# Transformer block: RMS norm, three-branch attention, gated MLP, merge, output norm

A Trainium2 kernel in Tile, and a series of changes to it. Each change is traced through the code, then its result is given.

The kernel normalises 512 rows of `x`, transposes them into `act_h` and `act_l` as a high and a low part, and runs the products with `w_in`, `w_up_a`, `w_up_b`, `w_out`, `w_ple` and `w_ple_gate` through one generator, `gemm()`, as a list of jobs with three matmuls per product. Those weights stream by DMA into three `raw` slots and are split by ScalarE and VectorE into `hi` and `lo`; PSUM has four tags "g", "s", "t" and "o" with two banks each. The attention, compression, spatial gating and output code calls `fill(n)` and `finish(name)` to interleave job units with its own matmuls, softmax steps and transposes. Deferred work waits as callables in `background`. `tc.manual_schedule()` keeps the issue order of the code, Tile places the waits, and pools opened and closed in phases share SBUF.

## The inputs

The reference program's inputs, by name, type and shape:

~~~text
x: float32 [1, 512, 2048]
p: float32 [1, 1, 512, 256]
norm_g: float32 [1, 2048]
w_in: float32 [1, 2048, 10800]
cmp_pe_k: float32 [1, 32, 64]
cmp_w1_k: float32 [1, 32, 64, 64]
cmp_w2_k: float32 [1, 64, 64]
cmp_pe_v: float32 [1, 32, 64]
cmp_w1_v: float32 [1, 32, 64, 64]
cmp_w2_v: float32 [1, 64, 64]
ln_v_g: float32 [1, 1024]
ln_v_b: float32 [1, 1024]
sgu_w: float32 [1, 8, 128, 128]
sgu_b: float32 [1, 8, 128]
w_up_a: float32 [1, 1024, 2048]
w_up_b: float32 [1, 1024, 2048]
w_out: float32 [1, 2048, 2048]
w_ple: float32 [1, 256, 2048]
w_ple_gate: float32 [1, 2048, 2048]
final_g: float32 [2048]
~~~

## The kernel

This version passes the check below.

~~~python
import math
from collections import deque
from contextlib import ExitStack
import numpy as np
import concourse.bass as bass
import concourse.tile as tile
from concourse import mybir
from concourse._compat import with_exitstack
from concourse.masks import make_identity
F32 = mybir.dt.float32
F32R = mybir.dt.float32r
AF = mybir.ActivationFunctionType
ALU = mybir.AluOpType
AX = mybir.AxisListType
PSUM = bass.MemoryType.PSUM
P = 128
S = 512
D = 2048
TT = S // P
KT = D // P
HEADS = 16
GROUPS = 4
HD = 64
NCMP = 32
EPS = 1e-6
MASKED = -3.0e32
C_Q, C_KV, C_G, C_ZA, C_UV, C_ZB, C_M = 0, 1024, 2560, 2608, 3632, 5680, 6704
SLOPE = [float(v) for v in np.power(
    np.float32(2.0), -8.0 * np.arange(1, HEADS + 1, dtype=np.float32) / HEADS).astype(np.float32)]
class Job:
    def __init__(self, name, kind, w, c0, cols, kt, act, evac, banks=None):
        self.name, self.kind, self.w, self.c0, self.cols, self.kt = name, kind, w, c0, cols, kt
        self.act, self.evac, self.banks = act, evac, banks
        self.per_sub = max(1, 512 // cols)
        self.per_load = 2 * self.per_sub
@with_exitstack
def kernel_body(ctx: ExitStack, tc: tile.TileContext, x, p, norm_g, w_in,
                      pe_k, w1_k, w2_k, pe_v, w1_v, w2_v, ln_g, ln_b, sgu_w, sgu_b,
                      w_up_a, w_up_b, w_out, w_ple, w_ple_gate, final_g, out):
    nc = tc.nc
    x, out = x[0], out[0]
    p = p[0, 0]
    norm_g, w_in, ln_g, ln_b, sgu_w, sgu_b = norm_g[0], w_in[0], ln_g[0], ln_b[0], sgu_w[0], sgu_b[0]
    pe_k, w1_k, w2_k, pe_v, w1_v, w2_v = pe_k[0], w1_k[0], w2_k[0], pe_v[0], w1_v[0], w2_v[0]
    w_up_a, w_up_b, w_out, w_ple, w_ple_gate = w_up_a[0], w_up_b[0], w_out[0], w_ple[0], w_ple_gate[0]
    ctx.enter_context(tc.manual_schedule())
    const = ctx.enter_context(tc.tile_pool(name="const", bufs=1))
    stream = ctx.enter_context(tc.tile_pool(name="stream", bufs=3))
    acts = ctx.enter_context(tc.tile_pool(name="acts", bufs=1))
    psum = ctx.enter_context(tc.tile_pool(name="psum", bufs=2, space=PSUM))
    def bank(kind, name):
        return psum.tile([P, 512], F32, tag=kind, name=name)
    ident = const.tile([P, P], F32, name="ident")
    make_identity(nc, ident)
    eps_t = const.tile([P, 1], F32, name="eps_t")
    nc.gpsimd.memset(eps_t, EPS)
    ph_act = ExitStack()
    actp = ph_act.enter_context(tc.tile_pool(name="actp", bufs=1, side="right"))
    act_h = actp.tile([P, KT, S], F32R, name="act_h")
    act_l = actp.tile([P, KT, S], F32R, name="act_l")
    ob_h = acts.tile([P, 8, S], F32R, name="ob_h")
    ob_l = acts.tile([P, 8, S], F32R, name="ob_l")
    def split(hi, lo, src, scale=None):
        if scale is None:
            nc.scalar.copy(hi, src)
            nc.vector.tensor_tensor(out=lo, in0=src, in1=hi.bitcast(F32), op=ALU.subtract)
        else:
            nc.scalar.mul(hi, src, scale)
            nc.vector.scalar_tensor_tensor(out=lo, in0=src, scalar=scale, in1=hi.bitcast(F32),
                                           op0=ALU.mult, op1=ALU.subtract)
    jobs, subs, loads = [], [], []
    background = deque()
    def add_job(job):
        first = 0
        while first < job.kt:
            n = min(job.per_load, job.kt - first)
            loads.append((job, first, n))
            for k in range(first, first + n, job.per_sub):
                subs.append((job, k, min(job.per_sub, first + n - k), len(loads) - 1))
            first += n
        jobs.append(job)
    raw, parts = {}, {}
    state = {"loads": 0, "subs": 0}
    def load_to(i):
        while state["loads"] <= min(i, len(loads) - 1):
            job, k0, n = loads[state["loads"]]
            t = stream.tile([P, n, job.cols], F32, tag="raw", name="raw")
            nc.sync.dma_start(t, job.w[k0 * P:(k0 + n) * P, job.c0:job.c0 + job.cols]
                              .rearrange("(k p) c -> p k c", p=P))
            raw[state["loads"]] = (t, k0)
            state["loads"] += 1
    def split_to(i):
        while state["subs"] <= min(i, len(subs) - 1):
            job, k, n, li = subs[state["subs"]]
            load_to(li + 2)
            t, k0 = raw[li]
            hi = stream.tile([P, n, job.cols], F32R, tag="hi", name="hi")
            lo = stream.tile([P, n, job.cols], F32R, tag="lo", name="lo")
            split(hi, lo, t[:, k - k0:k - k0 + n])
            parts[state["subs"]] = (hi, lo)
            state["subs"] += 1
    done = set()
    def gemm():
        si = 0
        for job in jobs:
            if job.kind == "T":
                ps = bank("g", "ps_" + job.name)
            else:
                ps = [bank(b, f"ps_{job.name}{t}") for t, b in enumerate(job.banks)]
            k = 0
            while k < job.kt:
                split_to(si + 2)
                for _ in range(2):
                    if background:
                        background.popleft()()
                n = subs[si][2]
                hi, lo = parts.pop(si)
                for j in range(n):
                    ah, al = job.act(k)
                    st, sp = k == 0, k == job.kt - 1
                    if job.kind == "T":
                        nc.tensor.matmul(ps, hi[:, j], ah, start=st, stop=False)
                        nc.tensor.matmul(ps, hi[:, j], al, start=False, stop=False)
                        nc.tensor.matmul(ps, lo[:, j], ah, start=False, stop=sp)
                        yield
                    else:
                        for t in range(TT):
                            o, sl = ps[t][:, :job.cols], slice(t * P, t * P + P)
                            nc.tensor.matmul(o, ah[:, sl], hi[:, j], start=st, stop=False)
                            nc.tensor.matmul(o, ah[:, sl], lo[:, j], start=False, stop=False)
                            nc.tensor.matmul(o, al[:, sl], hi[:, j], start=False, stop=sp)
                            if t < TT - 1:
                                yield
                        if not sp:
                            yield
                    k += 1
                si += 1
            job.evac(ps)
            done.add(job.name)
            yield
    run = None
    def fill(n):
        for _ in range(n):
            if next(run, None) is None and False:
                return
    def finish(name):
        while name not in done:
            next(run)
    ph_ab = ExitStack()
    mid = ph_ab.enter_context(tc.tile_pool(name="mid", bufs=1))
    ph_o = ExitStack()
    orow = ph_o.enter_context(tc.tile_pool(name="orow", bufs=1, side="right"))
    def h_act(k):
        return act_h[:, k], act_l[:, k]
    vt = mid.tile([P, 2, TT, GROUPS, 2 * HD], F32R, name="vt")
    gates = mid.tile([P, TT, 48], F32, name="gates")
    kc_h = mid.tile([P, GROUPS, NCMP], F32R, name="kc_h")
    kc_l = mid.tile([P, GROUPS, NCMP], F32R, name="kc_l")
    vc = mid.tile([P, GROUPS, HD], F32, name="vc")
    def kk(b, g):
        return g * 2 + b
    def evac_k(b, a):
        def f(ps):
            g0, g1 = kk(b, 2 * a), kk(b, 2 * a + 1)
            lo_r, up_r = slice(0, 64), slice(64, 128)
            for dst, srow, g in ((lo_r, lo_r, g0), (up_r, up_r, g1), (up_r, lo_r, g0), (lo_r, up_r, g1)):
                nc.scalar.copy(ob_h[dst, g], ps[srow])
            for dst, srow, g in ((lo_r, lo_r, g0), (up_r, up_r, g1), (up_r, lo_r, g0), (lo_r, up_r, g1)):
                nc.vector.tensor_tensor(out=ob_l[dst, g], in0=ps[srow], in1=ob_h[srow, g].bitcast(F32),
                                        op=ALU.subtract)
        return f
    def evac_v(b):
        def f(ps):
            for t in range(TT):
                src = ps[t][:, :256].rearrange("p (g d) -> p g d", g=GROUPS)
                split(vt[:, b, t, :, 0:HD], vt[:, b, t, :, HD:], src)
                if b == 1:
                    nc.scalar.activation(gates[:, t], ps[t][:, 256:304], AF.Tanh, scale=0.5)
                    nc.vector.tensor_scalar(out=gates[:, t], in0=gates[:, t], scalar1=1.0, scalar2=0.5,
                                            op0=ALU.add, op1=ALU.mult)
        return f
    qs = {}
    def evac_q(ft):
        def f(ps):
            for hh in range(2):
                h = 2 * ft + hh
                sc = 0.125 / SLOPE[h]
                q = mid.tile([P, S], F32R, tag="qs", name=f"qs{h}", bufs=6)
                a = slice(64 * hh, 64 * hh + 64)
                b = slice(64 - 64 * hh, 128 - 64 * hh)
                nc.scalar.mul(q[a], ps[a], sc)
                nc.vector.scalar_tensor_tensor(out=q[b], in0=ps[a], scalar=sc, in1=q[a].bitcast(F32),
                                               op0=ALU.mult, op1=ALU.subtract)
                qs[h] = q
        return f
    o32 = orow.tile([P, 8, S], F32, name="o32")
    half_done = set()
    tmp_pool = {}
    def put_o(ft, sl, t):
        if (ft, sl.start) in half_done:
            nc.vector.tensor_tensor(out=o32[:, ft, sl], in0=o32[:, ft, sl], in1=t, op=ALU.mult)
        else:
            nc.vector.tensor_copy(o32[:, ft, sl], t)
            half_done.add((ft, sl.start))
    def evac_za(ft):
        def f(ps):
            t = tmp_pool["p"].tile([P, S], F32, tag="zt", name="zt", bufs=tmp_pool["n"])
            nc.scalar.activation(t, ps, AF.Tanh, scale=0.5)
            for sl in (slice(256, 512), slice(0, 256)):
                if (ft, sl.start) in half_done:
                    nc.vector.scalar_tensor_tensor(out=t[:, sl], in0=t[:, sl], scalar=1.0, in1=ps[:, sl],
                                                   op0=ALU.add, op1=ALU.mult)
                    put_o(ft, sl, t[:, sl])
                else:
                    nc.vector.scalar_tensor_tensor(out=o32[:, ft, sl], in0=t[:, sl], scalar=1.0, in1=ps[:, sl],
                                                   op0=ALU.add, op1=ALU.mult)
                    half_done.add((ft, sl.start))
        return f
    xs, ys = ("g", "g", "s", "s"), ("t", "t", "o", "o")
    tok = {}
    def evac_c(which, a):
        def f(ps):
            t = tok[which]
            g0, g1 = 2 * a, 2 * a + 1
            nc.scalar.copy(t[0:64, g0, 1:513], ps[0:64])
            nc.vector.tensor_copy(t[64:128, g1, 0:512], ps[64:128])
            nc.scalar.copy(t[64:128, g0, 0:512], ps[0:64])
            nc.vector.tensor_copy(t[0:64, g1, 1:513], ps[64:128])
        return f
    for a in range(2):
        add_job(Job(f"kc{a}", "T", w_in, C_KV + 128 * a, 128, KT, h_act, evac_c("k", a)))
    for a in range(2):
        add_job(Job(f"vc{a}", "T", w_in, C_KV + 256 + 128 * a, 128, KT, h_act, evac_c("v", a)))
    for b, c in ((0, 512), (1, 1024)):
        for a in range(2):
            add_job(Job(f"k{b}{a}", "T", w_in, C_KV + c + 128 * a, 128, KT, h_act, evac_k(b, a)))
    add_job(Job("vs", "N", w_in, C_KV + 768, 256, KT, h_act, evac_v(0), xs))
    add_job(Job("vw", "N", w_in, C_KV + 1280, 304, KT, h_act, evac_v(1), ys))
    def q_job(ft):
        add_job(Job(f"q{ft}", "T", w_in, C_Q + 128 * ft, 128, KT, h_act, evac_q(ft)))
    def z_job(ft):
        add_job(Job(f"za{ft}", "T", w_in, C_ZA + 128 * ft, 128, KT, h_act, evac_za(ft)))
    for s in "q0 q1 z0 q2 q3 z1 q4 z2 q5 z3 q6 q7 z4 z5 z6 z7".split():
        (q_job if s[0] == "q" else z_job)(int(s[1]))
    phase_b_units = 16 * 14
    c_tiles = {}
    def evac_vn(c):
        def f(ps):
            vn, st = c_tiles["vn"], c_tiles["st"]
            for t in range(TT):
                nc.scalar.activation(vn[:, t, 512 * c:512 * c + 512], ps[t], AF.Gelu_apprx_tanh)
                nc.vector.bn_stats(st[:, t, c], vn[:, t, 512 * c:512 * c + 512])
        return f
    def evac_u(ft):
        def f(ps):
            nc.scalar.activation(c_tiles["uz"][:, ft], ps, AF.Gelu_apprx_tanh)
        return f
    def evac_zb(ft):
        def f(ps):
            uz = c_tiles["uz"]
            t = tmp_pool["p"].tile([P, S], F32, tag="zt", name="zt", bufs=tmp_pool["n"])
            nc.scalar.activation(t, ps, AF.Tanh, scale=0.5)
            nc.vector.scalar_tensor_tensor(out=t, in0=t, scalar=1.0, in1=ps, op0=ALU.add, op1=ALU.mult)
            nc.vector.tensor_tensor(out=t, in0=t, in1=uz[:, ft], op=ALU.mult)
            split(ob_h[:, ft], ob_l[:, ft], t, 0.5)
        return f
    for c in range(2):
        add_job(Job(f"vn{c}", "N", w_in, C_UV + 1024 + 512 * c, 512, KT, h_act, evac_vn(c), (xs, ys)[c]))
    for ft in range(8):
        add_job(Job(f"u{ft}", "T", w_in, C_UV + 128 * ft, 128, KT, h_act, evac_u(ft)))
    for ft in range(8):
        add_job(Job(f"zb{ft}", "T", w_in, C_ZB + 128 * ft, 128, KT, h_act, evac_zb(ft)))
    oa = {}
    def oa_act(k):
        return oa["h"][:, k], oa["l"][:, k]
    def ob_act(k):
        return ob_h[:, k], ob_l[:, k]
    merge_tiles = {}
    def evac_gate(f, n):
        def e(ps):
            t = tmp_pool["p"].tile([P, S], F32, tag=f"sig{n}", name=f"sig{n}")
            nc.scalar.activation(t, ps, AF.Tanh, scale=0.5)
            merge_tiles[n] = t
            if f == KT - 1 and n == 1:
                for i in range(KT - 1):
                    background.append(merged_split(i))
        return e
    split_done = set()
    def merged_split(f):
        def e():
            split(act_h[:, f], act_l[:, f], merge_tiles["m"][:, f], 0.5)
            split_done.add(f)
            if len(split_done) == KT:
                for tt in range(TT):
                    nc.gpsimd.dma_start(x2[:, tt], x[tt * P:tt * P + P])
        return e
    def evac_up(f, n):
        def e(ps):
            t = merge_tiles[n]
            nc.vector.scalar_tensor_tensor(out=t, in0=t, scalar=1.0, in1=ps, op0=ALU.add, op1=ALU.mult)
            if n == 1:
                nc.gpsimd.tensor_tensor(out=merge_tiles["m"][:, f], in0=merge_tiles[0], in1=t, op=ALU.add)
                if f == KT - 1:
                    background.append(merged_split(f))
        return e
    for f in range(KT):
        add_job(Job(f"ma{f}", "T", w_in, C_M + 128 * f, 128, KT, h_act, evac_gate(f, 0)))
        add_job(Job(f"mb{f}", "T", w_in, C_M + D + 128 * f, 128, KT, h_act, evac_gate(f, 1)))
        add_job(Job(f"ua{f}", "T", w_up_a, 128 * f, 128, 8, oa_act, evac_up(f, 0)))
        add_job(Job(f"ub{f}", "T", w_up_b, 128 * f, 128, 8, ob_act, evac_up(f, 1)))
    def merged_act(k):
        while k not in split_done:
            background.popleft()()
        return act_h[:, k], act_l[:, k]
    def evac_out(cg):
        def e(ps):
            while len(split_done) < KT:
                background.popleft()()
            for t in range(TT):
                sl = x2[:, t, 512 * cg:512 * cg + 512]
                nc.vector.tensor_tensor(out=sl, in0=sl, in1=ps[t], op=ALU.add)
        return e
    add_job(Job("pl0", "N", w_ple, 0, 512, 2, lambda k: p_act(k), lambda ps: evac_ple(0)(ps), ys))
    for cg in range(4):
        add_job(Job(f"wo{cg}", "N", w_out, 512 * cg, 512, KT, merged_act, evac_out(cg), (xs, ys)[cg % 2]))
    def x2_act(k):
        return (oa["h"], oa["l"])[0][:, k] if k < 8 else ob_h[:, k - 8], \
            oa["l"][:, k] if k < 8 else ob_l[:, k - 8]
    f_tiles = {}
    def p_act(k):
        return f_tiles["ph"][:, k], f_tiles["pl"][:, k]
    def evac_ple(cg):
        def e(ps):
            t = f_tiles["pool"].tile([P, TT, 512], F32, tag="ple", name="ple")
            for i in range(TT):
                nc.scalar.copy(t[:, i], ps[i])
            f_tiles["ple"] = t
        return e
    def evac_ple_gate(cg):
        def e(ps):
            for t in range(TT):
                sg = f_tiles["pool"].tile([P, 512], F32, tag="sg", name="sg")
                nc.scalar.activation(sg, ps[t], AF.Tanh, scale=0.5)
                nc.vector.scalar_tensor_tensor(out=sg, in0=sg, scalar=1.0, in1=f_tiles["ple"][:, t],
                                               op0=ALU.add, op1=ALU.mult)
                sl = x2[:, t, 512 * cg:512 * cg + 512]
                nc.vector.scalar_tensor_tensor(out=sl, in0=sg, scalar=0.5, in1=sl, op0=ALU.mult, op1=ALU.add)
                nc.scalar.activation(sg, sl, AF.Square, accum_out=f_tiles["ss"][:, t, cg:cg + 1])
        return e
    for cg in range(4):
        if cg:
            add_job(Job(f"pl{cg}", "N", w_ple, 512 * cg, 512, 2, p_act, evac_ple(cg), ys))
        add_job(Job(f"pg{cg}", "N", w_ple_gate, 512 * cg, 512, KT, x2_act, evac_ple_gate(cg), xs))
    run = gemm()
    with tc.tile_pool(name="xin", bufs=2) as xin:
        xt = []
        for t in range(TT):
            xt.append(xin.tile([P, D], F32, tag="xt", name=f"xt{t}"))
            if t < 2:
                nc.sync.dma_start(xt[t], x[t * P:t * P + P])
        gb = xin.tile([P, D], F32, name="gb", bufs=1)
        nc.sync.dma_start(gb, norm_g.unsqueeze(0).partition_broadcast(P) if False else
                          bass.AP(tensor=norm_g.tensor, offset=norm_g.offset, ap=[[0, P], [1, D]]))
        for t in range(2, TT):
            nc.sync.dma_start(xt[t], x[t * P:t * P + P])
        load_to(1)
        for t in range(TT):
            sq = xin.tile([P, D], F32, tag="sq", name="sq", bufs=1)
            st = xin.tile([P, 2], F32, tag="st", name="st")
            nc.scalar.activation(sq, xt[t], AF.Square, accum_out=st[:, 0:1])
            nc.scalar.activation(st[:, 1:2], st[:, 0:1], AF.Sqrt, bias=eps_t, scale=1.0 / D)
            nc.vector.reciprocal(st[:, 0:1], st[:, 1:2])
            nc.vector.scalar_tensor_tensor(out=xt[t], in0=xt[t], scalar=st[:, 0:1], in1=gb,
                                           op0=ALU.mult, op1=ALU.mult)
            for kg in range(4):
                b = bank("st"[kg % 2], "ps_x")
                for j in range(4):
                    k = 4 * kg + j
                    nc.tensor.transpose(b[:, j * P:j * P + P], xt[t][:, k * P:k * P + P], ident)
                bv = b.rearrange("p (k t) -> p k t", k=4)
                split(act_h[:, 4 * kg:4 * kg + 4, t * P:t * P + P], act_l[:, 4 * kg:4 * kg + 4, t * P:t * P + P], bv)
    b0 = mid.tile([P, S], F32, name="b0")
    c0 = mid.tile([P, TT, NCMP], F32, name="c0")
    cm = mid.tile([P, NCMP], F32, name="cm")
    nc.gpsimd.iota(b0, pattern=[[1, S]], base=-384, channel_multiplier=-1, allow_small_or_imprecise_dtypes=True)
    nc.gpsimd.affine_select(out=b0, in_=b0, pattern=[[-1, S]], compare_op=ALU.is_ge, fill=MASKED,
                            base=384, channel_multiplier=1)
    nc.gpsimd.iota(c0, pattern=[[-P, TT], [16, NCMP]], base=31, channel_multiplier=-1,
                   allow_small_or_imprecise_dtypes=True)
    nc.gpsimd.affine_select(out=c0, in_=c0, pattern=[[P, TT], [-16, NCMP]], compare_op=ALU.is_ge, fill=MASKED,
                            base=-31, channel_multiplier=1)
    nc.gpsimd.memset(cm, 1.0)
    nc.gpsimd.affine_select(out=cm, in_=cm, pattern=[[-16, NCMP]], compare_op=ALU.is_ge, fill=0.0,
                            base=-31, channel_multiplier=1)
    with tc.tile_pool(name="cmp", bufs=1) as cmp:
        w1t, w2t, pet = {}, {}, {}
        for n, w1, w2, pe in (("k", w1_k, w2_k, pe_k), ("v", w1_v, w2_v, pe_v)):
            w1t[n] = cmp.tile([P, 16, HD], F32, name="w1" + n)
            nc.sync.dma_start(w1t[n], w1.rearrange("l d e -> (l d) e").rearrange("(m p) e -> p m e", p=P))
            w2t[n] = cmp.tile([HD, 2, HD], F32, name="w2" + n)
            pet[n] = cmp.tile([NCMP, 2, HD], F32, name="pe" + n)
            for i in range(2):
                nc.sync.dma_start(w2t[n][:, i], w2)
                nc.sync.dma_start(pet[n][:, i], pe)
            tok[n] = cmp.tile([P, GROUPS, 546], F32, name="tok" + n)
            nc.gpsimd.memset(tok[n][:, :, 512:546], 0.0)
            nc.gpsimd.memset(tok[n][:, :, 0:1], 0.0)
        for n in "kv":
            b = bank("t", "ps_pe")
            nc.tensor.transpose(b[:, :NCMP], pet[n].rearrange("l i d -> l (i d)"), ident[:NCMP, :NCMP])
            nc.vector.tensor_copy(tok[n][0:64, 0, 513:545], b[0:64, :NCMP])
            nc.vector.tensor_copy(tok[n][64:128, 0, 512:544], b[64:128, :NCMP])
        finish("vc1")
        hid = {}
        def hidden(n):
            b = bank("o", "ps_hid")
            o = b[:HD, :132].rearrange("p (g n) -> p g n", g=GROUPS)
            for m in range(16):
                nc.tensor.matmul(o, w1t[n][:, m], tok[n][:, :, 1 + 2 * m:2 + 2 * m + 512:16],
                                 start=m == 0, stop=m == 15)
                if m % 4 == 3:
                    fill(1)
            c = cmp.tile([HD, 1], F32, name="c" + n)
            nc.vector.tensor_copy(c, b[:HD, 32:33])
            y = cmp.tile([HD, GROUPS, NCMP], F32, name="y" + n)
            nc.vector.tensor_scalar(out=y, in0=o[:, :, :NCMP], scalar1=c, scalar2=None, op0=ALU.add)
            t = cmp.tile([HD, GROUPS, NCMP], F32, name="t" + n)
            nc.scalar.activation(t, y, AF.Tanh, scale=0.5)
            nc.vector.scalar_tensor_tensor(out=y, in0=t, scalar=1.0, in1=y, op0=ALU.add, op1=ALU.mult)
            if n == "k":
                h = cmp.tile([HD, GROUPS, NCMP], F32, name="hidk")
                nc.vector.tensor_scalar(out=h, in0=y, scalar1=0.5, scalar2=None, op0=ALU.mult)
            else:
                h = cmp.tile([HD, GROUPS, 4, NCMP], F32, name="hidv")
                for r in range(4):
                    nc.vector.tensor_scalar(out=h[:, :, r], in0=y, scalar1=0.5, scalar2=None, op0=ALU.mult)
            hid[n] = h
        fill(4)
        hidden("k")
        fill(6)
        hidden("v")
        fill(6)
        b = bank("o", "ps_kc")
        nc.tensor.matmul(b[:, :128], w2t["k"].rearrange("e i f -> e (i f)"),
                         hid["k"].rearrange("e g n -> e (g n)"), start=True, stop=True)
        split(kc_h, kc_l, b[:, :128].rearrange("p (g n) -> p g n", g=GROUPS))
        b = bank("o", "ps_vc")
        for g in range(GROUPS):
            nc.tensor.matmul(b[:, g * HD:g * HD + HD], hid["v"][:, g].rearrange("e r n -> e (r n)"),
                             w2t["v"][:, 0], start=True, stop=True)
        nc.vector.tensor_copy(vc, b[:, :256].rearrange("p (g d) -> p g d", g=GROUPS))
        finish("q1")
    ph_b = ph_ab.enter_context(ExitStack())
    att = ph_b.enter_context(tc.tile_pool(name="att", bufs=1))
    tmp_pool.update(p=att, n=1)
    kcp = att.tile([P, 2, 224], F32R, name="kcp")
    vcb = att.tile([P, 2, P], F32, name="vcb")
    nc.vector.memset(kcp.bitcast(F32), 0.0)
    nc.gpsimd.memset(vcb, 0.0)
    slots = []
    for ft in range(8):
        slots += [(ft, 3, (0,)), (ft, 3, (1,)), (ft, 2, (0,)), (ft, 2, (1,)), (ft, 1, (0, 1)), (ft, 0, (0, 1))]
    prob, obank, oc_t, pct_t = {}, {}, {}, {}
    MOVE = {}
    def scores(s):
        ft, i, br = slots[s]
        finish(f"q{ft}")
        g, n = ft // 2, (i + 1) * P
        st = att.tile([P, 2, 2, 2], F32, tag="st", name="st", bufs=4)
        pts = []
        for hh in range(2):
            h = 2 * ft + hh
            b = bank("s", "ps_s")
            q = qs[h][:, i * P:i * P + P]
            o = b[:, :len(br) * n].rearrange("p (b n) -> p b n", b=len(br))
            s0 = kk(br[0], g)
            nc.tensor.matmul(o, q, ob_h[:, s0:s0 + len(br), :n], start=True, stop=False)
            nc.tensor.matmul(o, q, ob_l[:, s0:s0 + len(br), :n], start=False, stop=True)
            pt = att.tile([P, S], F32, tag="prob", name="prob", bufs=4)
            for j in range(len(br)):
                nc.vector.tensor_tensor_reduce(
                    out=pt[:, j * n:j * n + n], in0=o[:, j], in1=b0[:, 512 - n:], scale=-SLOPE[h], scalar=3.0e38,
                    op0=ALU.add, op1=ALU.min, accum_out=st[:, 0, j, hh:hh + 1])
            pts.append(pt)
        for hh in range(2):
            for j in range(len(br)):
                sl = pts[hh][:, j * n:j * n + n]
                nc.scalar.activation(sl, sl, AF.Exp, bias=st[:, 0, j, hh:hh + 1], scale=-1.0,
                                     accum_out=st[:, 1, j, hh:hh + 1])
        prob[s] = (pts, st)
    def weigh(s):
        ft, i, br = slots[s]
        n, nb = (i + 1) * P, len(br)
        pts, st = prob[s]
        nc.vector.reciprocal(st[:, 1, :nb], st[:, 1, :nb])
        gv = gates[:, i].rearrange("p (b h) -> p b h", b=3)[:, 1 + br[0]:1 + br[0] + nb, 2 * ft:2 * ft + 2]
        nc.vector.tensor_tensor(out=st[:, 0, :nb], in0=st[:, 1, :nb], in1=gv, op=ALU.mult)
        for hh in range(2):
            for j in range(nb):
                sl = pts[hh][:, j * n:j * n + n]
                nc.gpsimd.tensor_tensor(out=sl, in0=sl, in1=st[:, 0, j, hh:hh + 1].to_broadcast([P, n]), op=ALU.mult)
    def blocks(s):
        ft, i, br = slots[s]
        if i == 0:
            return [[(0, 0), (1, 0)]]
        res = []
        for j in range(len(br)):
            ks = list(range(i + 1))
            for a in range(0, len(ks), 2):
                res.append([(j, k) for k in ks[a:a + 2]])
        return res
    moved = {}
    def transpose_probs(s, bi):
        ft, i, br = slots[s]
        n = (i + 1) * P
        pts, _ = prob[s]
        bl = blocks(s)[bi]
        b = bank("t", "ps_t")
        for e, (j, k) in enumerate(bl):
            for hh in range(2):
                c = j * n + k * P
                nc.tensor.transpose(b[:, (2 * e + hh) * P:(2 * e + hh + 1) * P], pts[hh][:, c:c + P], ident)
        w = 256 * len(bl)
        hi = att.tile([P, S], F32R, tag="pth", name="pth", bufs=3)
        lo = att.tile([P, S], F32R, tag="ptl", name="ptl", bufs=3)
        split(hi[:, :w], lo[:, :w], b[:, :w])
        moved[s, bi] = (hi, lo)
    def values(s, bi):
        ft, i, br = slots[s]
        g = ft // 2
        bl = blocks(s)
        hi, lo = moved.pop((s, bi))
        if i % 2 == 1 and br[0] == 0 and bi == 0:
            obank[ft, i // 2] = bank("o", "ps_o")
        o = obank[ft, i // 2][:, (i % 2) * 256:(i % 2) * 256 + 256]
        for e, (j, k) in enumerate(bl[bi]):
            w = vt[:, br[j], k, g]
            first = br[j] == 0 and bi == 0 and e == 0
            last = br[j] == 1 and bi == len(bl) - 1 and e == len(bl[bi]) - 1
            nc.tensor.matmul(o, w, hi[:, e * 256:e * 256 + 256], start=first, stop=False)
            nc.tensor.matmul(o, w, lo[:, e * 256:e * 256 + 256], start=False, stop=last)
        if i % 2 == 0 and br[-1] == 1 and bi == len(bl) - 1:
            fold(ft, i // 2)
    def fold(ft, hf):
        o = obank.pop((ft, hf)).rearrange("p (i h q) -> p i h q", i=2, h=2)
        t = att.tile([P, 2, P], F32, tag="fold", name="fold", bufs=2)
        sl = slice(256 * hf, 256 * hf + 256)
        nc.scalar.copy(t[0:64], o[64:128, :, 0])
        nc.scalar.copy(t[64:128], o[0:64, :, 1])
        nc.vector.tensor_tensor(out=t[0:64], in0=t[0:64], in1=o[0:64, :, 0], op=ALU.add)
        nc.vector.tensor_tensor(out=t[64:128], in0=t[64:128], in1=o[64:128, :, 1], op=ALU.add)
        tf = t.rearrange("p i q -> p (i q)")
        nc.vector.tensor_tensor(out=tf, in0=tf, in1=oc_t[ft][:, sl], op=ALU.add)
        put_o(ft, sl, tf)
    def cmp_scores(g):
        for ft in (2 * g, 2 * g + 1):
            finish(f"q{ft}")
        for j, t in ((0, kc_h), (1, kc_l)):
            nc.gpsimd.tensor_copy(kcp[:, j, 96:128], t[:, g].bitcast(F32))
        b = bank("t", "ps_c")
        for r in range(4):
            for j in range(2):
                nc.tensor.matmul(b, kcp[:, j, 96 - 32 * r:224 - 32 * r], qs[4 * g + r],
                                 start=r == 0 and j == 0, stop=r == 3 and j == 1)
        t = att.tile([P, S], F32, tag="ct", name="ct", bufs=2)
        nc.scalar.copy(t, b)
        pct_t["s"] = t
    def cmp_softmax(g):
        b = bank("t", "ps_c")
        for i in range(TT):
            nc.tensor.transpose(b[:, i * P:i * P + P], pct_t["s"][:, i * P:i * P + P], ident)
        c = att.tile([P, TT, 4, NCMP], F32, tag="ct", name="cs", bufs=2)
        st = att.tile([P, 2, TT, 4], F32, tag="cst", name="cst", bufs=2)
        nc.vector.tensor_tensor(out=c, in0=b.rearrange("p (i r n) -> p i r n", i=TT, r=4),
                                in1=c0.unsqueeze(2).to_broadcast([P, TT, 4, NCMP]), op=ALU.add)
        nc.vector.tensor_reduce(out=st[:, 0], in_=c, axis=AX.X, op=ALU.max)
        nc.vector.tensor_tensor(out=c, in0=c, in1=st[:, 0].unsqueeze(3).to_broadcast([P, TT, 4, NCMP]),
                                op=ALU.subtract)
        for r in range(4):
            nc.scalar.activation(c[:, :, r], c[:, :, r], AF.Exp, scale=SLOPE[4 * g + r])
        pct_t["c"] = (c, st)
    def cmp_weigh(g):
        c, st = pct_t["c"]
        nc.vector.tensor_reduce(out=st[:, 0], in_=c, axis=AX.X, op=ALU.add)
        nc.vector.reciprocal(st[:, 0], st[:, 0])
        nc.vector.tensor_tensor(out=st[:, 1], in0=st[:, 0], in1=gates[:, :, 4 * g:4 * g + 4], op=ALU.mult)
        nc.gpsimd.tensor_tensor(out=c, in0=c, in1=st[:, 1].unsqueeze(3).to_broadcast([P, TT, 4, NCMP]), op=ALU.mult)
        nc.gpsimd.tensor_tensor(out=c[:, 0], in0=c[:, 0], in1=cm.unsqueeze(1).to_broadcast([P, 4, NCMP]), op=ALU.mult)
    def cmp_transpose(g):
        c, _ = pct_t["c"]
        b = bank("t", "ps_c")
        for i in range(TT):
            nc.tensor.transpose(b[:, i * P:i * P + P], c[:, i].rearrange("p r n -> p (r n)"), ident)
        t = att.tile([P, S], F32, tag="pct", name="pct")
        nc.scalar.copy(t, b)
        pct_t["p"] = t
        for r in range(4):
            nc.gpsimd.tensor_copy(vcb[32 * r:32 * r + 32, r // 2, (r % 2) * HD:(r % 2) * HD + HD],
                                  vc[32 * r:32 * r + 32, g])
    def cmp_values(ft):
        b = bank("t", "ps_c")
        nc.tensor.matmul(b, vcb[:, ft % 2], pct_t["p"], start=True, stop=True)
        t = att.tile([P, S], F32, tag="oc", name="oc", bufs=2)
        nc.scalar.copy(t, b)
        oc_t[ft] = t
    events = []
    n = len(slots)
    for s in range(n + 1):
        if s < n:
            ft, i, br = slots[s]
            first = s % 6 == 0
            events.append((scores, s))
            events.append((weigh, s))
        if s >= 1:
            nb = len(blocks(s - 1))
            for bi in range(nb):
                events.append((transpose_probs, s - 1, bi))
            for bi in range(nb):
                events.append((values, s - 1, bi))
        if s < n:
            g = ft // 2
            if ft % 2 == 0:
                todo = {0: [(cmp_scores, g)], 1: [(cmp_softmax, g)], 2: [(cmp_weigh, g), (cmp_transpose, g)],
                        3: [(cmp_values, ft)]}
            else:
                todo = {0: [(cmp_values, ft)]}
            events += todo.get(s % 6, [])
    order = []
    for e in events:
        order.append(e)
    pe_events = [e for e in order if e[0] not in (weigh, cmp_weigh)]
    credit, per = 0.0, phase_b_units / len(pe_events)
    for e in order:
        e[0](*e[1:])
        if e[0] not in (weigh, cmp_weigh):
            credit += per
            fill(int(credit))
            credit -= int(credit)
    finish("za7")
    ph_ab.close()
    oap = ctx.enter_context(tc.tile_pool(name="oap", bufs=1))
    oa["h"] = oap.tile([P, 8, S], F32R, name="oa_h")
    oa["l"] = oap.tile([P, 8, S], F32R, name="oa_l")
    for ft in range(8):
        background.append(lambda ft=ft: split(oa["h"][:, ft], oa["l"][:, ft], o32[:, ft], 0.5))
    with tc.tile_pool(name="mlp", bufs=1) as mlp:
        vn = mlp.tile([P, TT, 1024], F32, name="vn")
        st = mlp.tile([P, TT, 2, 6], F32, name="bst")
        ws = mlp.tile([P, 8, P], F32, name="ws")
        bs = mlp.tile([P, 8, P], F32, name="bs")
        tri = mlp.tile([P, P], F32, name="tri")
        c_tiles.update(vn=vn, st=st)
        nc.sync.dma_start(ws, sgu_w.rearrange("g t s -> t g s"))
        nc.sync.dma_start(bs, bass.AP(tensor=sgu_b.tensor, offset=sgu_b.offset, ap=[[0, P], [P, 8], [1, P]]))
        nc.gpsimd.memset(tri, 1.0)
        nc.gpsimd.affine_select(out=tri, in_=tri, pattern=[[1, P]], compare_op=ALU.is_ge, fill=0.0,
                                base=0, channel_multiplier=-1)
        fill(16)
        for hf in range(2):
            b = bank("to"[hf], "ps_w")
            for j in range(4):
                nc.tensor.transpose(b[:, j * P:j * P + P], ws[:, 4 * hf + j], ident)
            nc.vector.tensor_tensor(out=ws[:, 4 * hf:4 * hf + 4], in0=b.rearrange("p (g t) -> p g t", g=4),
                                    in1=tri.unsqueeze(1).to_broadcast([P, 4, P]), op=ALU.mult)
        with tc.tile_pool(name="lnp", bufs=1) as lnp:
            lg = lnp.tile([P, 1024], F32, name="lg")
            lb = lnp.tile([P, 1024], F32, name="lb")
            for t, src in ((lg, ln_g), (lb, ln_b)):
                nc.sync.dma_start(t, bass.AP(tensor=src.tensor, offset=src.offset, ap=[[0, P], [1, 1024]]))
            finish("vn1")
            mv = mlp.tile([P, TT, 2], F32, name="mv")
            for t in range(TT):
                nc.vector.bn_aggr(mv[:, t], st[:, t])
            sd = mlp.tile([P, TT], F32, name="sd")
            nc.scalar.activation(sd, mv[:, :, 1], AF.Sqrt, bias=eps_t)
            nc.vector.reciprocal(sd, sd)
            for t in range(TT):
                nc.vector.tensor_scalar(out=vn[:, t], in0=vn[:, t], scalar1=mv[:, t, 0:1], scalar2=sd[:, t:t + 1],
                                        op0=ALU.subtract, op1=ALU.mult)
                nc.gpsimd.tensor_tensor(out=vn[:, t], in0=vn[:, t], in1=lg, op=ALU.mult)
                nc.gpsimd.tensor_tensor(out=vn[:, t], in0=vn[:, t], in1=lb, op=ALU.add)
        while background:
            background.popleft()()
        ph_o.close()
        with tc.tile_pool(name="uzp", bufs=1) as uzp:
            uz = uzp.tile([P, 8, S], F32, name="uz")
            c_tiles["uz"] = uz
            tmp_pool.update(p=uzp, n=2)
            for g in range(8):
                finish(f"u{g}")
                if g < 2:
                    continue
                for gg in ((0, 1, 2) if g == 2 else (g,)):
                    b = bank("st"[gg % 2], "ps_sv")
                    for c in range(TT):
                        nc.tensor.matmul(b[:, c * P:c * P + P], vn[:, c, gg * P:gg * P + P], ws[:, gg],
                                         start=True, stop=True)
                    sv = vn[:, :, gg * P:gg * P + P]
                    nc.vector.tensor_tensor(out=sv, in0=b.rearrange("p (c t) -> p c t", c=TT),
                                            in1=bs[:, gg].unsqueeze(1).to_broadcast([P, TT, P]), op=ALU.add)
                    nc.gpsimd.tensor_tensor(out=uz[:, gg].rearrange("p (c t) -> p c t", c=TT),
                                            in0=uz[:, gg].rearrange("p (c t) -> p c t", c=TT), in1=sv, op=ALU.mult)
                    fill(3)
            finish("zb7")
    mp = ctx.enter_context(tc.tile_pool(name="mp", bufs=1))
    m32 = mp.tile([P, KT, S], F32, name="m32")
    merge_tiles["m"] = m32
    x2 = m32.rearrange("p f t -> p (f t)").rearrange("p (t c) -> p t c", t=TT)
    fp = ctx.enter_context(tc.tile_pool(name="fp", bufs=1))
    f_tiles["ph"] = fp.tile([P, 2, S], F32R, name="ph")
    f_tiles["pl"] = fp.tile([P, 2, S], F32R, name="pl")
    f_tiles["ss"] = fp.tile([P, TT, 4], F32, name="ss")
    with tc.tile_pool(name="sigp", bufs=2) as sigp:
        tmp_pool["p"] = sigp
        p_nat = sigp.tile([P, TT, 256], F32, name="p_nat", bufs=1)
        nc.gpsimd.dma_start(p_nat, p.rearrange("(t p) c -> p t c", p=P))
        finish("ua8")
        for j in range(2):
            b = bank("o", "ps_p")
            for t in range(TT):
                nc.tensor.transpose(b[:, t * P:t * P + P], p_nat[:, t, j * P:j * P + P], ident)
            split(f_tiles["ph"][:, j], f_tiles["pl"][:, j], b)
        finish(f"ub{KT - 1}")
    ple0 = ctx.enter_context(tc.tile_pool(name="ple0", bufs=1))
    f_tiles["pool"] = ple0
    free_banks = {0: "gs", 1: "to", 2: "gs", 3: "to"}
    for cg in range(4):
        finish(f"wo{cg}")
        if cg == 3:
            ph_act.close()
            fq = f_tiles["pool"] = ctx.enter_context(tc.tile_pool(name="fq", bufs=2))
        fill(6)
        for j in range(4):
            k = 4 * cg + j
            b = bank(free_banks[cg][j % 2], "ps_x2")
            for t in range(TT):
                nc.tensor.transpose(b[:, t * P:t * P + P], x2[:, t, k * P:k * P + P], ident)
            h, l = x2_act(k)
            split(h, l, b)
            if cg < 3:
                fill(4)
            else:
                fill(8)
    fg = fq.tile([P, D], F32, name="fg", bufs=1)
    nc.gpsimd.dma_start(fg, bass.AP(tensor=final_g.tensor, offset=final_g.offset, ap=[[0, P], [1, D]]))
    finish("pg3")
    ss = f_tiles["ss"]
    tot = fp.tile([P, TT], F32, name="tot", bufs=1)
    for t in range(TT):
        nc.vector.tensor_reduce(out=tot[:, t:t + 1], in_=ss[:, t], axis=AX.X, op=ALU.add)
    nc.scalar.activation(tot, tot, AF.Sqrt, bias=eps_t, scale=1.0 / D)
    nc.vector.reciprocal(tot, tot)
    for t in range(TT):
        nc.vector.scalar_tensor_tensor(out=x2[:, t], in0=x2[:, t], scalar=tot[:, t:t + 1], in1=fg,
                                       op0=ALU.mult, op1=ALU.mult)
        nc.sync.dma_start(out[t * P:t * P + P], x2[:, t])
_INS = ["x", "p", "norm_g", "w_in", "cmp_pe_k", "cmp_w1_k", "cmp_w2_k", "cmp_pe_v", "cmp_w1_v", "cmp_w2_v",
        "ln_v_g", "ln_v_b", "sgu_w", "sgu_b", "w_up_a", "w_up_b", "w_out", "w_ple", "w_ple_gate", "final_g"]
_OUTS = [((1, 512, 2048), "float32")]
def kernel(**inputs):
    import concourse.bacc as _bacc
    from concourse.bass_utils import run_bass_kernel_spmd as _run
    nc = _bacc.Bacc("TRN2", target_bir_lowering=False, num_devices=1)
    arrays, args = {}, []
    for name in _INS:
        a = np.ascontiguousarray(inputs[name])
        arrays[f"in_{name}_dram"] = a
        args.append(nc.dram_tensor(f"in_{name}_dram", a.shape, mybir.dt.from_np(a.dtype), kind="ExternalInput").ap())
    for i, (shape, dtype) in enumerate(_OUTS):
        dt = mybir.dt.from_np(np.dtype(dtype))
        args.append(nc.dram_tensor(f"out_{i}_dram", shape, dt, kind="ExternalOutput").ap())
    with tile.TileContext(nc) as tc:
        kernel_body(tc, *args)
    r = _run(nc, [arrays], core_ids=[0])
    return r.results[0]["out_0_dram"]
~~~

## The check

Each version is built for the chip and then run in the instruction-level simulator with its race detector on. The run must end, and the outputs must be finite and agree with the reference within bounds. A version can fail by a data race (a PSUM bank conflict among them), a semaphore race, a deadlock, NaN or inf, wrong values, a read of memory that it has not written, or a refusal by the build. The simulator fills memory that was never written with NaN and refuses most reads of bytes that still belong to an earlier tile. Tile gives a tile its slot at its first write; tiles of one tag take their slots in the order in which the code first writes them, while other ready work may be reordered; a deadlock over slots is found when the kernel is built.

## Change 1, to the kernel above

~~~diff
--- before.py
+++ after.py
@@ -204,7 +204,7 @@
             half_done.add((ft, sl.start))
     def evac_za(ft):
         def f(ps):
-            t = tmp_pool["p"].tile([P, S], F32, tag="zt", name="zt", bufs=tmp_pool["n"])
+            t = tmp_pool["p"].tile([P, S], F32, tag="zt", name="zt")
             nc.scalar.activation(t, ps, AF.Tanh, scale=0.5)
             for sl in (slice(256, 512), slice(0, 256)):
                 if (ft, sl.start) in half_done:
@@ -258,7 +258,7 @@
     def evac_zb(ft):
         def f(ps):
             uz = c_tiles["uz"]
-            t = tmp_pool["p"].tile([P, S], F32, tag="zt", name="zt", bufs=tmp_pool["n"])
+            t = tmp_pool["p"].tile([P, S], F32, tag="zt", name="zt")
             nc.scalar.activation(t, ps, AF.Tanh, scale=0.5)
             nc.vector.scalar_tensor_tensor(out=t, in0=t, scalar=1.0, in1=ps, op0=ALU.add, op1=ALU.mult)
             nc.vector.tensor_tensor(out=t, in0=t, in1=uz[:, ft], op=ALU.mult)
~~~

The change removes `bufs=tmp_pool["n"]` from the `zt` tiles of `evac_za` and `evac_zb`, so each takes the buffer count of the pool it is drawn from. Two things are to be checked: whether each `zt` in `uzp` can be released by work that does not wait on the next `zt`, and whether `zt` in `att` keeps a slot count that `evac_za` can run with.

In `evac_zb` the tile `t` is written by the Tanh on ScalarE, updated twice on VectorE, and read by `split(ob_h[:, ft], ob_l[:, ft], t, 0.5)` on both engines. The other operands are `ps`, `uz[:, ft]`, `ob_h` and `ob_l`. All eight `uz` products are issued before `zb0` is evacuated: after the last one only `fill(3)` runs, and a "T" job takes 17 units. `uzp` has `bufs=1`, so the next Tanh waits for that `split`, which was issued earlier. Meanwhile the next job accumulates in the second "g" bank, and the job after it needs the bank that the earlier evacuation frees. Every wait points back, so one slot suffices.

`att` is opened with `bufs=1`, and `tmp_pool.update(p=att, n=1)` had asked for the same count. `finish("q1")` stops before `z0`, and `finish("za7")` precedes `ph_ab.close()`, so all eight `evac_za` draw from `att`. Their last readers of `t` are VectorE instructions that write `o32`, and none of these needs another `zt`.

Verdict: it passes the check.

Result: the version passed the check.

## Change 2, to the kernel above

~~~diff
--- before.py
+++ after.py
@@ -320,7 +320,6 @@
                 sl = x2[:, t, 512 * cg:512 * cg + 512]
                 nc.vector.tensor_tensor(out=sl, in0=sl, in1=ps[t], op=ALU.add)
         return e
-    add_job(Job("pl0", "N", w_ple, 0, 512, 2, lambda k: p_act(k), lambda ps: evac_ple(0)(ps), ys))
     for cg in range(4):
         add_job(Job(f"wo{cg}", "N", w_out, 512 * cg, 512, KT, merged_act, evac_out(cg), (xs, ys)[cg % 2]))
     def x2_act(k):
@@ -348,8 +347,7 @@
                 nc.scalar.activation(sg, sl, AF.Square, accum_out=f_tiles["ss"][:, t, cg:cg + 1])
         return e
     for cg in range(4):
-        if cg:
-            add_job(Job(f"pl{cg}", "N", w_ple, 512 * cg, 512, 2, p_act, evac_ple(cg), ys))
+        add_job(Job(f"pl{cg}", "N", w_ple, 512 * cg, 512, 2, p_act, evac_ple(cg), ys))
         add_job(Job(f"pg{cg}", "N", w_ple_gate, 512 * cg, 512, KT, x2_act, evac_ple_gate(cg), xs))
     run = gemm()
     with tc.tile_pool(name="xin", bufs=2) as xin:
@@ -706,24 +704,22 @@
     m32 = mp.tile([P, KT, S], F32, name="m32")
     merge_tiles["m"] = m32
     x2 = m32.rearrange("p f t -> p (f t)").rearrange("p (t c) -> p t c", t=TT)
-    fp = ctx.enter_context(tc.tile_pool(name="fp", bufs=1))
-    f_tiles["ph"] = fp.tile([P, 2, S], F32R, name="ph")
-    f_tiles["pl"] = fp.tile([P, 2, S], F32R, name="pl")
-    f_tiles["ss"] = fp.tile([P, TT, 4], F32, name="ss")
     with tc.tile_pool(name="sigp", bufs=2) as sigp:
         tmp_pool["p"] = sigp
-        p_nat = sigp.tile([P, TT, 256], F32, name="p_nat", bufs=1)
-        nc.gpsimd.dma_start(p_nat, p.rearrange("(t p) c -> p t c", p=P))
-        finish("ua8")
-        for j in range(2):
-            b = bank("o", "ps_p")
-            for t in range(TT):
-                nc.tensor.transpose(b[:, t * P:t * P + P], p_nat[:, t, j * P:j * P + P], ident)
-            split(f_tiles["ph"][:, j], f_tiles["pl"][:, j], b)
         finish(f"ub{KT - 1}")
-    ple0 = ctx.enter_context(tc.tile_pool(name="ple0", bufs=1))
-    f_tiles["pool"] = ple0
+    fp = ctx.enter_context(tc.tile_pool(name="fp", bufs=1))
+    p_nat = fp.tile([P, TT, 256], F32, name="p_nat", bufs=1)
+    nc.gpsimd.dma_start(p_nat, p.rearrange("(t p) c -> p t c", p=P))
+    f_tiles["ph"] = fp.tile([P, 2, S], F32R, name="ph", bufs=1)
+    f_tiles["pl"] = fp.tile([P, 2, S], F32R, name="pl", bufs=1)
+    f_tiles["ss"] = fp.tile([P, TT, 4], F32, name="ss", bufs=1)
+    finish("wo0")
     free_banks = {0: "gs", 1: "to", 2: "gs", 3: "to"}
+    for j in range(2):
+        b = bank("o", "ps_p")
+        for t in range(TT):
+            nc.tensor.transpose(b[:, t * P:t * P + P], p_nat[:, t, j * P:j * P + P], ident)
+        split(f_tiles["ph"][:, j], f_tiles["pl"][:, j], b)
     for cg in range(4):
         finish(f"wo{cg}")
         if cg == 3:
~~~

The change queues `pl0` after `wo3`, opens `fp` after `sigp` closes, prepares `ph` and `pl` after `wo0`, and drops `ple0`. Two things are to be checked: whether `ph`, `pl` and `f_tiles["pool"]` are set before `pl0` uses them, and whether at `cg == 3` the `ps_x2` tiles can get "t" and "o" slots without waiting on work issued after them.

`wo0` accumulates in "g" and "s", and no unit of `wo1` is issued when `finish("wo0")` returns, so both `ps_p` tiles get "o" slots and `split` fills `ph` and `pl`. `f_tiles["pool"]` becomes `fq` at `cg == 3`, after `finish("wo3")` and before `fill(6)` starts `pl0`. The first place holds.

`pl0` uses `ys`, so its first two accumulators take both "t" slots. It needs eight units, and its evacuation comes in the eighth. `fill(6)` issues k=0 for four token tiles and k=1 for two, then stops. At `j == 0` the transposes into `ps_x2` ask for a "t" slot, with 2 of 2 held.

Those slots are released by `nc.scalar.copy(t[:, i], ps[i])`, issued inside `fill(8)`, after `split(h, l, b)`. The order is manual, and the Trainium skill's PSUM page calls ScalarE's queue strict FIFO. So these copies stand behind the copy in `split`, which waits for the transposes, which wait for the slot. The circle is closed; later weight splits are stuck behind it, so the three `raw` slots stay held too.

Verdict: it deadlocks.

Result: the version deadlocked.

~~~text
DeadlockException: Deadlock detected!
Tile ps_x2_11648 (needed by I-11649, InstMatmult from kernel.py::733) is waiting for a slot of tag 't' of pool 'psum' (bufs=2); all of that tag's slots are held by ps_pl00_11616, ps_pl01_11617.
Tile raw_11711 (needed by I-11712, InstDMACopy from kernel.py::88) is waiting for a slot of tag 'raw' (without tag= or offset=, a tile's tag is its name) of pool 'stream' (bufs=3); all of that tag's slots are held by raw_11574, raw_11620, raw_11670.
If the tiles on a line above must be live at the same time, raise bufs= for their tag or give some of them another tag.
  line 768, in kernel: with tile.TileContext(nc) as tc:
~~~

## Change 3, to the kernel above

~~~diff
--- before.py
+++ after.py
@@ -686,6 +686,25 @@
             uz = uzp.tile([P, 8, S], F32, name="uz")
             c_tiles["uz"] = uz
             tmp_pool.update(p=uzp, n=2)
+            mv = uzp.tile([P, TT, 2], F32, name="mv")
+            sd = uzp.tile([P, TT], F32, name="sd")
+            zt0 = uzp.tile([P, S], F32, tag="zt", name="zt0", bufs=2)
+            nc.gpsimd.memset(zt0[:, 0:1], 0.0)
+            with tc.tile_pool(name="lnp", bufs=1) as lnp:
+                lg = lnp.tile([P, 1024], F32, name="lg")
+                lb = lnp.tile([P, 1024], F32, name="lb")
+                for t, src in ((lg, ln_g), (lb, ln_b)):
+                    nc.sync.dma_start(t, bass.AP(tensor=src.tensor, offset=src.offset, ap=[[0, P], [1, 1024]]))
+                finish("vn1")
+                for t in range(TT):
+                    nc.vector.bn_aggr(mv[:, t], st[:, t])
+                nc.scalar.activation(sd, mv[:, :, 1], AF.Sqrt, bias=eps_t)
+                nc.vector.reciprocal(sd, sd)
+                for t in range(TT):
+                    nc.vector.tensor_scalar(out=vn[:, t], in0=vn[:, t], scalar1=mv[:, t, 0:1], scalar2=sd[:, t:t + 1],
+                                            op0=ALU.subtract, op1=ALU.mult)
+                    nc.gpsimd.tensor_tensor(out=vn[:, t], in0=vn[:, t], in1=lg, op=ALU.mult)
+                    nc.gpsimd.tensor_tensor(out=vn[:, t], in0=vn[:, t], in1=lb, op=ALU.add)
             for g in range(8):
                 finish(f"u{g}")
                 if g < 2:
@@ -744,6 +763,8 @@
     fg = fq.tile([P, D], F32, name="fg", bufs=1)
     nc.gpsimd.dma_start(fg, bass.AP(tensor=final_g.tensor, offset=final_g.offset, ap=[[0, P], [1, D]]))
     finish("pg3")
+    while background:
+        background.popleft()()
     ss = f_tiles["ss"]
     tot = fp.tile([P, TT], F32, name="tot", bufs=1)
     for t in range(TT):
~~~

The change adds inside `uzp` a layer-norm block over `vn` with its own `mv`, `sd` and `lnp`, a `zt0` tile with a one-column memset, and a drain of `background` after `pg3`. Two things are to be checked: whether `vn` holds the layer norm of the `evac_vn` output exactly once when the `ps_sv` matmuls read it, and whether `lnp` fits in SBUF beside `uzp`.

`evac_vn` writes the Gelu output to `vn` and its `nc.vector.bn_stats` to `st`. The diff only adds lines, so the earlier `lnp` block in `mlp` still runs: it aggregates `st` into a mean m and a reciprocal deviation r, and rewrites `vn` in place as y = (v - m) * r * `lg` + `lb`. No line writes `st` after that.

The added block then aggregates the same `st`, so its `mv` and `sd` again hold the m and r of the raw Gelu output. It applies them to y: `vn` becomes (y - m) * r * `lg` + `lb`. That is a second affine step with statistics that are not those of y. The `ps_sv` matmuls read this `vn`, and the error passes through `uz`, `ob_h`, `ob_l` and the merge into the output.

As to space, `stream` 24, `acts` 32, `actp` 64, `oap` 32, `mlp` 25, `uzp` 20, `lnp` 8 and `ident` 0.5 come to about 206 KiB, under the 208 KiB that the Trainium skill's SBUF page gives. The block fits, builds and computes wrong values.

Verdict: it gives wrong values.

Result: the version gave wrong values.

~~~text
output 0 (1, 512, 2048): relative error 6.436e-01 (under 2e-2 is asked for); farthest at (0, 60, 941): -1.5506770610809326 for 2.7156856060028076
~~~

## Change 4, to the kernel above

~~~diff
--- before.py
+++ after.py
@@ -685,7 +685,8 @@
         with tc.tile_pool(name="uzp", bufs=1) as uzp:
             uz = uzp.tile([P, 8, S], F32, name="uz")
             c_tiles["uz"] = uz
-            tmp_pool.update(p=uzp, n=2)
+            tz = ctx.enter_context(tc.tile_pool(name="tz", bufs=2, side="right")) if False else uzp
+            tmp_pool["p"] = tz
             for g in range(8):
                 finish(f"u{g}")
                 if g < 2:
@@ -702,6 +703,8 @@
                                             in0=uz[:, gg].rearrange("p (c t) -> p c t", c=TT), in1=sv, op=ALU.mult)
                     fill(3)
             finish("zb7")
+    while background:
+        background.popleft()()
     mp = ctx.enter_context(tc.tile_pool(name="mp", bufs=1))
     m32 = mp.tile([P, KT, S], F32, name="m32")
     merge_tiles["m"] = m32
~~~

The change sets `tmp_pool["p"]` to `uzp` through `tz`, leaves `tmp_pool["n"]` at its earlier value, and drains `background` before `mp` opens. Two things are to be checked: whether any callable drained there touches only tiles that exist and are live, and whether `evac_zb` can run with the `zt` slots that `tmp_pool["n"]` gives it, each released before the next needs it.

`background` is filled in three places: the eight `oa` splits, `evac_gate` at `f == KT - 1`, and `evac_up` at `f == KT - 1`. The eight splits are popped by `gemm()`, two at each of the first four k steps of `vn0` inside `fill(16)`, and the `while background` loop before `ph_o.close()` would take any that were left, while `o32` is live. The other two belong to jobs `mb15` and `ub15`, queued after `zb7`, and `finish("zb7")` returns at the yield right after that job's evacuation, before `ma0` starts. The new loop therefore meets an empty deque and calls nothing, so no tile of the unopened `mp` is touched.

The condition `if False` makes `tz` equal to `uzp`, and `tmp_pool["n"]` is still 1 from `att`. One `zt` slot of 2 KiB is thus shared by eight `evac_zb` calls. Each call writes `t` with Tanh, updates it twice on VectorE, and ends with `split`, read by ScalarE and VectorE into `ob_h` and `ob_l`. For its `zt` slot the next Tanh waits only for these, all issued before it. The next job's matmuls use the second of two "g" banks, so no earlier reader waits on later work.

Verdict: it passes the check.

Result: the version passed the check.

## Change 5, to the kernel above

This one passes the check and is taken as given; a later change starts from it.

~~~diff
--- before.py
+++ after.py
@@ -258,7 +258,7 @@
     def evac_zb(ft):
         def f(ps):
             uz = c_tiles["uz"]
-            t = tmp_pool["p"].tile([P, S], F32, tag="zt", name="zt", bufs=tmp_pool["n"])
+            t = tmp_pool["p"].tile([P, S], F32, tag="zt", name="zt", bufs=2)
             nc.scalar.activation(t, ps, AF.Tanh, scale=0.5)
             nc.vector.scalar_tensor_tensor(out=t, in0=t, scalar=1.0, in1=ps, op0=ALU.add, op1=ALU.mult)
             nc.vector.tensor_tensor(out=t, in0=t, in1=uz[:, ft], op=ALU.mult)
~~~

## Change 6, to the kernel above

~~~diff
--- before.py
+++ after.py
@@ -217,6 +217,7 @@
                     half_done.add((ft, sl.start))
         return f
     xs, ys = ("g", "g", "s", "s"), ("t", "t", "o", "o")
+    vs_b, vw_b = ("t", "t", "s", "s"), ("o", "o", "t", "t")
     tok = {}
     def evac_c(which, a):
         def f(ps):
@@ -234,8 +235,8 @@
     for b, c in ((0, 512), (1, 1024)):
         for a in range(2):
             add_job(Job(f"k{b}{a}", "T", w_in, C_KV + c + 128 * a, 128, KT, h_act, evac_k(b, a)))
-    add_job(Job("vs", "N", w_in, C_KV + 768, 256, KT, h_act, evac_v(0), xs))
-    add_job(Job("vw", "N", w_in, C_KV + 1280, 304, KT, h_act, evac_v(1), ys))
+    add_job(Job("vs", "N", w_in, C_KV + 768, 256, KT, h_act, evac_v(0), vs_b))
+    add_job(Job("vw", "N", w_in, C_KV + 1280, 304, KT, h_act, evac_v(1), vw_b))
     def q_job(ft):
         add_job(Job(f"q{ft}", "T", w_in, C_Q + 128 * ft, 128, KT, h_act, evac_q(ft)))
     def z_job(ft):
~~~

The change moves the accumulators of job `vs` to banks "t", "t", "s", "s" and those of `vw` to "o", "o", "t", "t". Two things are to be checked: whether both "t" tiles of `vs` are read by `evac_v(0)` and released before `vw` first writes its own, and whether the "o" tiles `ps_kc` and `ps_vc` are released by work issued before `vw` needs their slots.

`vs` writes its four accumulators in two "t" and two "s" slots. The earlier holders, the `ps_x` and `ps_pe` tiles, have their `split` and `tensor_copy` readers issued before `finish("vc1")`. When the 16 k steps of `vs` end, `job.evac(ps)` issues, for each accumulator, one ScalarE copy and one VectorE subtraction into `vt`. Only then does `gemm()` start `vw`, whose first two accumulators go to "o" and the last two to "t". The third waits for `evac_v(0)`, already issued, whose instructions read only `vt` and the results of matmuls issued earlier. The 2 "t" slots pass on without a circle.

The "o" tag is used by two `ps_hid` tiles, then `ps_kc` and `ps_vc`. From `finish("vc1")` to `ps_vc`, the fills give 4+4+6+4+6 = 24 units, while the jobs `k00` to `k11` take 4 * 17 = 68 units before `vs` begins. The readers `split(kc_h, kc_l, ...)` and `nc.vector.tensor_copy(vc, ...)` are issued before `finish("q1")` advances to `vw`. Both "o" slots are therefore freed by earlier work.

Verdict: it passes the check.

Result: the version passed the check.

## Change 7, on top of change 5

~~~diff
--- before.py
+++ after.py
@@ -204,7 +204,7 @@
             half_done.add((ft, sl.start))
     def evac_za(ft):
         def f(ps):
-            t = tmp_pool["p"].tile([P, S], F32, tag="zt", name="zt", bufs=tmp_pool["n"])
+            t = tmp_pool["p"].tile([P, S], F32, tag="zt", name="zt", bufs=2)
             nc.scalar.activation(t, ps, AF.Tanh, scale=0.5)
             for sl in (slice(256, 512), slice(0, 256)):
                 if (ft, sl.start) in half_done:
@@ -685,7 +685,7 @@
         with tc.tile_pool(name="uzp", bufs=1) as uzp:
             uz = uzp.tile([P, 8, S], F32, name="uz")
             c_tiles["uz"] = uz
-            tmp_pool.update(p=uzp, n=2)
+            tmp_pool["p"] = uzp
             for g in range(8):
                 finish(f"u{g}")
                 if g < 2:
@@ -739,9 +739,7 @@
             split(h, l, b)
             if cg < 3:
                 fill(4)
-            else:
-                fill(8)
-    fg = fq.tile([P, D], F32, name="fg", bufs=1)
+    fg = fp.tile([P, D], F32, name="fg", bufs=1)
     nc.gpsimd.dma_start(fg, bass.AP(tensor=final_g.tensor, offset=final_g.offset, ap=[[0, P], [1, D]]))
     finish("pg3")
     ss = f_tiles["ss"]
~~~

The change gives `zt` in `evac_za` a literal `bufs=2`, stops updating `tmp_pool["n"]`, removes `fill(8)` at `cg == 3`, and allocates `fg` from `fp` instead of `fq`. Two things are to be checked: whether `att` with two `zt` slots fits in SBUF beside the other pools open then, and whether `fp` with `fg` fits beside every pool open during its lifetime.

When `att` is open, so are `stream` with 24 KiB per partition, `acts` with 32, `actp` with 64, `orow` with 16, `ident` with 0.5, and `mid` with 33.375 (`vt` 16, six `qs` 12, `b0` 2, the rest 3.375). That is 169.875 KiB. The Trainium skill's SBUF page leaves about 208 KiB usable, so at most 38.125 remain.

`att` holds `prob` 8, `pth` and `ptl` 12, `ct` 4, `oc` 4, `pct` 2, `fold` 2, `kcp` 1.75, `vcb` 1 and the statistics 0.375, which is 35.125 KiB. In the version it starts from, `evac_za` asked for `tmp_pool["n"]`, which is 1 there, and one `zt` of 2 KiB fitted. With `bufs=2` the two slots add 4 KiB, and the pool is at least 1 KiB too large.

`fp` is a second fault: with the 8 KiB `fg` it takes 16 KiB beside 184.5 of other pools, leaving under 8 for the 12 KiB of `sigp`. `att` closes at `ph_ab.close()`, before `fp` opens, so the build meets `att` first.

Verdict: the build refuses it.

Result: the version was refused by the build.

~~~text
ValueError: Not enough space for pool "att" with 39.125 kb per partition, max_allocated=0 in MemoryType.SB. There was 37.9375 kb per partition left
  Pool allocated at kernel.py:454
  line 771, in kernel: kernel_body(tc, *args)
~~~
